# A change to a kernel

A Trainium2 kernel in Tile. Each change is traced through the code before it is run; then its result is given, and at the end why.

## The inputs

From the reference program:

~~~python
D_MODEL = 1024
BATCH = 1
SEQ = 256
DEPTH = 1
HEAD_DIM = 64
SWA_Q_HEADS = 8
SWA_KV_HEADS = 2
SWA_GROUP = SWA_Q_HEADS // SWA_KV_HEADS
WINDOW = 128
FOX_HEADS = 8
Q_BLOCK = 128
N_EXPERTS = 32
TOP_K = 4
D_FF = D_MODEL
SWIGLU_LIMIT = 7.0
SWIGLU_ALPHA = 1.702
EXPERT_BLOCK = 256
LN_EPS = 1e-5
DEEPNORM_ALPHA = (2.0 * DEPTH) ** 0.25
DEEPNORM_BETA = (8.0 * DEPTH) ** -0.25
SWA_Q_W = SWA_Q_HEADS * HEAD_DIM
SWA_KV_W = SWA_KV_HEADS * HEAD_DIM
FOX_W = FOX_HEADS * HEAD_DIM
IN_SPLITS = (SWA_Q_W, SWA_KV_W, SWA_KV_W, FOX_W, FOX_W, FOX_W, FOX_HEADS, D_MODEL, D_MODEL)
IN_WIDTH = sum(IN_SPLITS)
kernel_name = 'hybrid_swa_sink_fox_moe_deepnorm'
_drawn_inputs = setup_inputs
def setup_inputs(seed: int = 0) -> dict:
    key = jax.random.key(seed)
    ks = jax.random.split(key, 20)
    beta = DEEPNORM_BETA
    def dense(k, shape, fan_in, scale=1.0):
        return jax.random.normal(k, shape, jnp.float32) * (scale * fan_in ** -0.5)
    kin = jax.random.split(ks[0], len(IN_SPLITS))
    in_scales = (1.0, 1.0, beta, 1.0, 1.0, beta, 1.0, 1.0, 1.0)
    w_in = jnp.concatenate([dense(kin[i], (DEPTH, D_MODEL, w), D_MODEL, in_scales[i]) for i, w in enumerate(IN_SPLITS)], axis=-1)
    return {
        'x': jax.random.normal(ks[1], (BATCH, SEQ, D_MODEL), jnp.float32),
        'w_in': w_in,
        'b_forget': 2.0 + 4.0 * jax.random.uniform(ks[2], (DEPTH, FOX_HEADS), jnp.float32),
        'sink': 0.5 * jax.random.normal(ks[3], (DEPTH, SWA_KV_HEADS, SWA_GROUP), jnp.float32),
        'w_proj_swa': dense(ks[4], (DEPTH, SWA_Q_W, D_MODEL), SWA_Q_W, beta),
        'w_proj_fox': dense(ks[5], (DEPTH, FOX_W, D_MODEL), FOX_W, beta),
        'w_out': dense(ks[6], (DEPTH, D_MODEL, D_MODEL), D_MODEL, beta),
        'ln1_g': 1.0 + 0.02 * jax.random.normal(ks[7], (DEPTH, D_MODEL), jnp.float32),
        'ln1_b': 0.02 * jax.random.normal(ks[8], (DEPTH, D_MODEL), jnp.float32),
        'w_router': dense(ks[9], (DEPTH, D_MODEL, N_EXPERTS), D_MODEL),
        'b_router': 0.01 * jax.random.normal(ks[10], (DEPTH, N_EXPERTS), jnp.float32),
        'w_gate_up': dense(ks[11], (DEPTH, N_EXPERTS, D_MODEL, 2 * D_FF), D_MODEL, beta),
        'b_gate_up': 0.01 * jax.random.normal(ks[12], (DEPTH, N_EXPERTS, 2 * D_FF), jnp.float32),
        'w_down': dense(ks[13], (DEPTH, N_EXPERTS, D_FF, D_MODEL), D_FF, beta),
        'b_down': 0.01 * jax.random.normal(ks[14], (DEPTH, N_EXPERTS, D_MODEL), jnp.float32),
        'ln2_g': 1.0 + 0.02 * jax.random.normal(ks[15], (DEPTH, D_MODEL), jnp.float32),
        'ln2_b': 0.02 * jax.random.normal(ks[16], (DEPTH, D_MODEL), jnp.float32),
    }
def setup_inputs(seed=0):
    import zlib
    import numpy as np
    out = dict(_drawn_inputs(seed))
    spreads = {}
    factors = {'b_forget': 41.224,
     'sink': 24.195,
     'b_router': 6.54,
     'b_gate_up': 26.253,
     'b_down': 8.0,
     'ln2_g': 8.11,
     'ln2_b': 8.14}
    for name, (base, spread) in spreads.items():
        noise = np.random.default_rng([zlib.crc32(name.encode()), seed]).standard_normal(out[name].shape)
        drawn = base * np.exp(spread * noise) if base else spread * noise
        out[name] = __import__('jax').numpy.asarray(drawn.astype(out[name].dtype))
    for name, factor in factors.items():
        out[name] = (out[name] * factor).astype(out[name].dtype)
    return out
~~~

## The kernel

This version passes the check below. Parts that the changes do not touch are left out, as marked.

~~~python
import math
from contextlib import ExitStack
import numpy as np
import concourse.bass as bass
import concourse.tile as tile
from concourse import mybir
from concourse.bass import ds
F32 = mybir.dt.float32
F32R = mybir.dt.float32r
I32 = mybir.dt.int32
AF = mybir.ActivationFunctionType
OP = mybir.AluOpType
AX = mybir.AxisListType
ET = mybir.EngineType
PSUM = bass.MemoryType.PSUM
P = 128
D = 1024
T = 256
NE = 32
CAP = 64
NEXTRA = T // CAP - 1
NSLOT = 16
NORM = 8
REST = 14
OVER = 20
SMALL = 32
EPS = 1e-5
ALPHA = 2.0 ** 0.25
BIG = 1.0e30
QA, KA, VA, QF, KF, VF, FL, GA, GF, WIN = 0, 512, 640, 768, 1280, 1792, 2304, 2312, 3336, 4360
def layer(tc, x, w_in, b_forget, sink, w_proj_swa, w_proj_fox, w_out, ln1_g, ln1_b, w_router, b_router,
# ... lines 32 to 35 left out
    pe, act, dve, pool, sp = nc.tensor, nc.scalar, nc.vector, nc.gpsimd, nc.sync
    def row_bcast(ap, n):
        return bass.AP(tensor=ap.tensor, offset=ap.offset, ap=[[0, P], [1, n]])
    with ExitStack() as ctx:
        per = ctx.enter_context(tc.tile_pool(name="per", bufs=1))
        slot_of = [4, 5, 1, 0, 7, 8, 2, 3, 9, 6]
        small = ExitStack()
        slots = {i: small.enter_context(tc.tile_pool(name=f"slot{i}", bufs=1, side="right")) for i in reversed(slot_of[1:] + slot_of[:1])}
        ctx.enter_context(tc.manual_schedule())
        def slot_tile(i, dt=F32):
            return slots[i].tile([P, 4096], dt, name="w", tag="w")
        h_perm = per.tile([P, 2, 8, P], F32, name="h_perm")
        ident = per.tile([P, P], F32, name="ident")
        bT = per.tile([P, 8, 2, NE], F32, name="bT")
        iota_s = per.tile([P, CAP], F32, name="iota_s")
        posm = per.tile([P, 2, NE], F32, name="posm")
        gate = per.tile([P, 2, NE], F32, name="gate")
        novf = per.tile([1, 1], I32, name="novf")
        oexp = per.tile([1, NSLOT], I32, name="oexp")
        ooff = per.tile([P, NSLOT], F32, name="ooff")
        cnt = per.tile([P, NE], F32, name="cnt")
        ones = per.tile([P, P], F32, name="ones")
        eps = per.tile([P, 1], F32, name="eps")
        gcol = per.tile([P, 2, 8], F32, name="gcol")
        warm = per.tile([P, 1], F32, name="warm")
        alpha_i = per.tile([P, P], F32, name="alpha_i")
        top = per.tile([P, 2, 8], F32, name="top")
        mask = per.tile([P, 2, NE], F32, name="mask")
        sel = per.tile([P, 2, 4, NE], F32, name="sel")
        def carve(tl, state, shape):
            n = int(np.prod(shape))
            v = tl[:, state[0]:state[0] + n]
            state[0] += n
            assert state[0] <= 4096
            names = "abcd"[:len(shape)]
            if len(shape) > 1:
                v = v.rearrange("p (" + " ".join(names) + ") -> p " + " ".join(names),
                                **{k: s for k, s in zip(names, shape)})
            return v
        flip = [0]
        def evac(dst, src, scale=None):
            flip[0] ^= 1
            if flip[0]:
                act.activation(dst, src, AF.Copy, scale=1.0 if scale is None else scale)
            elif scale is None:
                dve.tensor_copy(dst, src)
            else:
                dve.tensor_scalar(dst, src, scale, None, op0=OP.mult)
        def busy(pt, n):
            for _ in range(n):
                pe.matmul(pt, ones, ones, start=True, stop=True)
        def table(func):
            act.activation(warm, eps, func)
        def split(hi, lo, src):
            act.activation(hi, src, AF.Copy)
            dve.tensor_tensor(lo, src, hi.bitcast(F32), op=OP.subtract)
        items = [("G", 0, q) for q in range(4)]
        for e in range(1, NE):
            items += [("G", e, q) for q in range(4)] + [("D", e - 1, q) for q in range(2)]
        items += [("D", NE - 1, q) for q in range(2)]
        where, nxt, used, big = {}, [0], [0], []
        def fetch(kind, e, q, r, n=1, steps=1):
            src, m = (w_gate_up, 2) if kind == "G" else (w_down, 4)
            src = src[e].rearrange("a (p c) n -> p (a c) n", c=8)[:, m * q:m * q + m * n, :]
            dst, k = r.rearrange("p (c n) -> p c n", c=m * n), m * n // steps
            for i in range(0, m * n, k):
                sp.dma_start(dst[:, i:i + k], src[:, i:i + k])
        def fetch_last(r):
            src, dst = w_down[NE - 1].rearrange("(p c) n -> p c n", c=8), r.rearrange("p (c n) -> p c n", c=8)
            for c0 in (0, 2, 4):
                sp.dma_start(dst[:, c0:c0 + 2], src[:, c0:c0 + 2])
            for k, c0, c1 in ((0, 6, 8), (1, 6, 7), (1, 7, 8)):
                ks = slice(512 * k, 512 * k + 512)
                sp.dma_start(dst[:, c0:c1, ks], src[:, c0:c1, ks])
        def big_tile():
            return big[(nxt[0] - 2) // 2 % 5].tile([P, 2 * 4096], F32, name="ww", tag="ww")
        def load_next(n=1):
            for _ in range(n):
                i = nxt[0]
                kind, e, q = items[i]
                if i < SMALL:
                    r = extra.tile([P, 4096], F32, name="w") if i == 10 else slot_tile(slot_of[(i - (i > 10)) % 10])
                    where[kind, e, q] = r
                    fetch(kind, slice(e, e + 1), q, r)
                    nxt[0] += 1
                    continue
                r = big_tile()
                where[kind, e] = r
                for a in range(2):
                    where[kind, e, q + a] = r[:, 4096 * a:4096 * a + 4096]
                if i + 2 < len(items):
                    fetch(kind, slice(e, e + 1), q, r, 2, 4 if i + 8 >= len(items) else 2 if i + 26 >= len(items) else 1)
                else:
                    fetch_last(r)
                nxt[0] += 2
        def refill(n, keep=0):
            used[0] += n
            while nxt[0] < len(items):
                i = nxt[0] + (nxt[0] >= SMALL)
                if i - (11 if i < 21 else 10) >= used[0] - keep:
                    break
                if nxt[0] >= SMALL and not big:
                    if used[0] < SMALL:
                        break
                    extra_ctx.close()
                    small.close()
                    for u in reversed(range(5)):
                        big.append(ctx.enter_context(tc.tile_pool(name=f"two{u}", bufs=1, side="right")))
                    big.reverse()
                load_next()
# ... lines 146 to 160 left out
        with tc.tile_pool(name="hd", bufs=1) as hd:
            x_sb = hd.tile([P, 2, D], F32, name="x_sb")
            for t in range(2):
                sp.dma_start(x_sb[:, t], x[t * P:(t + 1) * P])
            tri = hd.tile([P, P], F32, name="tri")
            wr = hd.tile([P, 8, NE], F32, name="wr")
            brt = hd.tile([P, NE], F32, name="brt")
            lnr = hd.tile([16, P], F32, name="lnr")
            SUBS = [[(KA, 128)], [(VA, 128), (FL, 8)], [(QA, 128), (QA + 256, 128)], [(QA + 128, 128), (QA + 384, 128)]]
# ... lines 170 to 172 left out
            def load_in(i):
                r = waits[i % 3 if i < 12 else i % 2]
                n = sum(m for _, m in SUBS[i])
                raws[i] = []
                o = 0
                for n0, m in SUBS[i]:
                    dst = r[:, 8 * o:8 * (o + m)].rearrange("p (c n) -> p c n", n=m)
                    sp.dma_start(dst, w_in_v[:, :, n0:n0 + m])
                    raws[i].append(dst)
                    o += m
            p2_ctx = ExitStack()
            with ExitStack() as at_ctx:
                at_pool = ExitStack()
                at = at_pool.enter_context(tc.tile_pool(name="at", bufs=1))
                pjp = at_ctx.enter_context(tc.tile_pool(name="pj", bufs=2, space=PSUM))
                scp = at_ctx.enter_context(tc.tile_pool(name="sc", bufs=3, space=PSUM))
                tpp = at_ctx.enter_context(tc.tile_pool(name="tp", bufs=3, space=PSUM))
# ... lines 190 to 199 left out
                bfb = at.tile([P, 8], F32, name="bfb")
                sp.dma_start(bfb, row_bcast(b_forget, 8))
                snk = at.tile([P, 8], F32, name="snk")
                sp.dma_start(snk, row_bcast(sink, 8))
                dve.tensor_scalar(tri, jp, 0.0, None, op0=OP.is_ge)
                neg1 = at.tile([P, P], F32R, name="neg1")
                act.activation(neg1, ones, AF.Copy, scale=-1.0)
                odd = at.tile([P, 2], F32, name="odd")
# ... lines 208 to 210 left out
                v = at.tile([P, 2, 640], F32, name="v")
                cau = at.tile([P, 2, P], F32, name="cau")
                swa = at.tile([P, 3, P], F32, name="swa")
# ... lines 214 to 223 left out
                LF = at.tile([P, 2, 2, P], F32, name="S", bufs=2)
                pool.memset(LF, 0.0)
                x_v = x_sb.rearrange("p t (i c) -> p t c i", c=8)
                def turn_x(t, c0):
                    pt = (tpp if t else pjp).tile([P, 4, P], F32, name="tp" if t else "pj")
                    for c in range(4):
                        pe.transpose(pt[:, c, :], x_v[:, t, c0 + c, :], ident)
                    cs = slice(c0, c0 + 4)
                    split(xh[:, cs, t * P:(t + 1) * P], xl[:, cs, t * P:(t + 1) * P], pt)
                hls = {}
                def split_in(i, parts=(0, 1)):
                    if i >= len(SUBS):
                        return
# ... lines 237 to 253 left out
                def projT(i, dst, scale=None):
                    hi, lo = hls[i]
                    n = hi.shape[2] // P
                    pt = pjp.tile([P, 2, T], F32, name="pj")
                    for j in range(n):
                        cs = slice(j * P, (j + 1) * P)
                        for c in range(8):
                            pe.matmul(pt[:, j, :], hi[:, c, cs], xh[:, c, :], start=c == 0, stop=False)
                            pe.matmul(pt[:, j, :], hi[:, c, cs], xl[:, c, :], start=False, stop=False)
                            pe.matmul(pt[:, j, :], lo[:, c, cs], xh[:, c, :], start=False, stop=c == 7)
                    evac(dst, pt if n > 1 else pt[:, 0], scale)
                def projN(i, dst):
                    hi, lo = hls[i]
                    n = hi.shape[2]
                    pt = pjp.tile([P, 2, 256], F32, name="pj")
                    for t in range(2):
                        ts = slice(t * P, (t + 1) * P)
                        for c in range(8):
                            pe.matmul(pt[:, t, :n], xh[:, c, ts], hi[:, c, :], start=c == 0 and t == 0, stop=False)
                            pe.matmul(pt[:, t, :n], xh[:, c, ts], lo[:, c, :], start=False, stop=False)
                            pe.matmul(pt[:, t, :n], xl[:, c, ts], hi[:, c, :], start=False, stop=c == 7 and t == 1)
                    for d, c0, c1 in dst:
                        evac(d, pt[:, :, c0:c1])
                fl = at.tile([P, 2, 8], F32, name="fl")
                idle = scp.tile([P, 384], F32, name="sc")[:, :P]
# ... lines 279 to 291 left out
                lf = at.tile([P, 2, 8], F32, name="lf")
                z, az, e1, u1, ln_u, d1, m1 = [at.tile([P, 2, 8], F32, name=f"lf{i}") for i in range(7)]
# ... lines 294 to 309 left out
                cum = at.tile([P, 2, 384], F32R, name="cum")
                cq = at.tile([P, 2, 8], F32, name="cq")
                def cums():
                    pt = tpp.tile([P, 2, T], F32, name="tp")
# ... lines 314 to 317 left out
                    hi = at.tile([P, 2, T], F32R, name="S", bufs=2)
                    act.activation(hi, pt, AF.Copy)
                    even = hi.bitcast(F32)
                    lo = at.tile([P, 2, T], F32, name="PT")
# ... lines 322 to 326 left out
                    pq = tpp.tile([P, 2, 8], F32, name="tp")
# ... lines 328 to 335 left out
                nsnk = at.tile([P, 8], F32, name="nsnk")
                dve.tensor_scalar(nsnk, snk, -1.0, None, op0=OP.mult)
                st, PTs = {}, {}
                PTb.append(at.tile([P, 2, 384], F32, name="PT"))
                def scores(i):
# ... lines 341 to 343 left out
                    sc = [scp.tile([P, 384], F32, name="sc") for _ in range(2)]
# ... lines 345 to 354 left out
                    S = at.tile([P, 2, 384], F32, name="S", bufs=2)
                    mx = at.tile([P, 2, 2], F32, name="mx", bufs=2)
                    sm = at.tile([P, 2, 2], F32, name="sm", bufs=2)
# ... lines 358 to 377 left out
                    if not fox:
                        es = at.tile([P, 2, 2], F32, name="es", bufs=2)
# ... lines 380 to 388 left out
                def transposes(i):
                    S, PT = st[i], PTb[i % 2]
                    for s in range(2):
                        pt = tpp.tile([P, 384], F32, name="tp")
                        for b in range(3):
                            pe.transpose(pt[:, b * P:(b + 1) * P], S[:, s, b * P:(b + 1) * P], ident)
                        act.activation(PT[:, s], pt, AF.Copy)
                    PTs[i] = PT
                def pv(i):
                    fox, j = divmod(i, 4)
                    PT = PTs[i]
                    yt = tpp.tile([P, T], F32, name="tp")
                    for b, (o0, o1, c0) in enumerate(((0, 256, 0), (128, 256, 256))):
                        for s in range(2):
                            vc = 128 + 64 * (2 * j + s) if fox else 64 * s
                            pe.matmul(yt[64 * s:64 * s + 64, o0:o1], v[:, b, vc:vc + 64],
                                      PT[:, s, c0:c0 + o1 - o0], start=b == 0, stop=b == 1)
                    split(yh[:, fox, j], yl[:, fox, j], yt)
                hl, more2 = {}, []
                def split_u(u):
# ... lines 409 to 418 left out
                    else:
                        w_r = p2.tile([P, 2, 512], F32R, name="w_r", bufs=5)
# ... lines 421 to 424 left out
                for i in range(10):
# ... lines 426 to 437 left out
                    if i == 0:
                        pt = tpp.tile([P, 8, 2 * NE], F32, name="tp")
# ... lines 440 to 460 left out
                    if i == 8:
                        at_pool.close()
                        p2 = p2_ctx.enter_context(tc.tile_pool(name="p2", bufs=1))
# ... lines 464 to 471 left out
            xp = ctx.enter_context(tc.tile_pool(name="xp", bufs=2, space=PSUM))
            gp = ctx.enter_context(tc.tile_pool(name="gp", bufs=2, space=PSUM))
            accp = ctx.enter_context(tc.tile_pool(name="acc", bufs=1, space=PSUM))
            def acc_tiles():
                return [[accp.tile([P, 512], F32, name=f"acc{t}{k}") for k in range(2)] for t in range(2)]
            wb = hd.tile([P, 8, NE], F32, name="wb")
            gnat = hd.tile([P, 2, 8], F32, name="gnat")
            sums = hd.tile([P, 2, NE], F32, name="sums")
            lower = acc_tiles()
            banks = {(0, n0): lower[n0 // 2][n0 % 2] for n0 in range(4)}
            for i in range(2):
                banks[1, i] = gp.tile([P, 512], F32, name="G")
                banks[1, 2 + i] = xp.tile([P, 512], F32, name="X")
            def mix_lo(n0):
                ns = slice(2 * n0, 2 * n0 + 2)
                dve.tensor_tensor(xl[:, ns], raw_f[:, ns], xh[:, ns].bitcast(F32), op=OP.subtract)
# ... lines 488 to 514 left out
            mv = hd.tile([P, 2, 2], F32, name="mv")
            stt = [hd.tile([P, 2, 6], F32, name=f"stt{t}") for t in range(2)]
            rs = hd.tile([P, 2], F32, name="rs")
            nm = hd.tile([P, 2], F32, name="nm")
            OH0 = hd.tile([P, 2, 2, CAP], F32, name="OH0")
            tix = hd.tile([P, 2, 8], mybir.dt.uint32, name="tix")
            iota_e = hd.tile([P, NE], F32, name="iota_e")
            lgN = hd.tile([P, 2, NE], F32, name="lgN")
            shf = hd.tile([P, 2, NE], F32, name="shf")
            pool.iota(iota_e, pattern=[[1, NE]], base=0, channel_multiplier=0, allow_small_or_imprecise_dtypes=True)
            def out_proj(c, t, k):
                ts = slice(t * P, (t + 1) * P)
                hi, lo = hl[16 + 2 * c + k]
                for a, w in ((xh, hi), (xh, lo), (xl, hi)):
                    pe.matmul(po[t][k], a[:, c, ts], w, start=c == 0 and a is xh and w is hi, stop=c == 7 and a is xl)
            def residual(t, k):
                ks = slice(512 * k, 512 * k + 512)
                dve.scalar_tensor_tensor(r[:, t, ks], r[:, t, ks], ALPHA, po[t][k], op0=OP.mult, op1=OP.add)
                dve.bn_stats(stt[t][:, k], r[:, t, ks])
                if k:
                    dve.bn_aggr(mv[:, t], stt[t])
                    act.activation(rs[:, t:t + 1], mv[:, t, 1:2], AF.Sqrt, bias=eps)
            def shift(t):
                dve.reciprocal(rs[:, t:t + 1], rs[:, t:t + 1])
                dve.scalar_tensor_tensor(nm[:, t:t + 1], mv[:, t, 0:1], -1.0, rs[:, t:t + 1], op0=OP.mult, op1=OP.mult)
                dve.scalar_tensor_tensor(shf[:, t], sums[:, 0], nm[:, t:t + 1], sums[:, 1], op0=OP.mult, op1=OP.add)
            def normed(t):
                for k in range(2):
                    act.activation(h_perm[:, t].rearrange("p c i -> p i c")[:, 64 * k:64 * k + 64],
                                   r[:, t, 512 * k:512 * k + 512].rearrange("p (i c) -> p i c", c=8),
                                   AF.Identity, bias=nm[:, t:t + 1], scale=rs[:, t:t + 1])
            hT = {}
            def turn(t, k, eng):
                pt = gp.tile([P, 4, P], F32, name="G")
                for c in range(4):
                    pe.transpose(pt[:, c, :], r[:, t, (4 * k + c) * P:(4 * k + c + 1) * P], ident)
                hT[t, k] = p2.tile([P, 4, P], F32, name="hT", bufs=2)
                if eng is act:
                    act.activation(hT[t, k], pt, AF.Copy)
                else:
                    dve.tensor_copy(hT[t, k], pt)
            lg = {}
            def logits(t, k):
                if k == 0:
                    lg[t] = accp.tile([P, NE], F32, name="acc00")
                for c in range(4):
                    pe.matmul(lg[t], hT[t, k][:, c, :], wr[:, 4 * k + c, :], start=k + c == 0, stop=k == 1 and c == 3)
            def choice(t):
                dve.scalar_tensor_tensor(lgN[:, t], lg[t], rs[:, t:t + 1], shf[:, t], op0=OP.mult, op1=OP.add)
                dve.max(top[:, t], lgN[:, t])
                dve.max_index(tix[:, t], top[:, t], lgN[:, t])
                shp = [P, 4, NE]
                dve.tensor_tensor(sel[:, t], iota_e[:, None, :].to_broadcast(shp),
                                  tix[:, t, :4, None].to_broadcast(shp), op=OP.is_equal)
                dve.tensor_reduce(mask[:, t], sel[:, t].rearrange("p k e -> p e k"), axis=AX.X, op=OP.add)
            def positions(t, pause=None):
                pt = accp.tile([P, NE], F32, name="acc01")
                if t:
                    pe.matmul(pt, ones, mask[:, 0], start=True, stop=False)
                if pause:
                    pause(3)
                pe.matmul(pt, tri, mask[:, t], start=not t, stop=True)
                if pause:
                    pause(2)
                dve.tensor_mul(posm[:, t], pt, mask[:, t])
                dve.tensor_tensor(OH0[:, t], iota_s[:, None, :].to_broadcast([P, 2, CAP]),
                                  posm[:, t, 0:2, None].to_broadcast([P, 2, CAP]), op=OP.is_equal)
            def gather0(t, h):
                for c in range(4):
                    pe.matmul(pg[h][:, c, :], h_perm[:, t, 4 * h + c, :], OH0[:, t].rearrange("p a s -> p (a s)"),
                              start=t == 0 and c == 0, stop=t == 1 and c == 3)
            for c in range(4):
# ... lines 587 to 590 left out
                if c == 0:
                    pt = gp.tile([P, 16], F32, name="G")
# ... lines 593 to 598 left out
                if c == 2:
                    pt = gp.tile([P, 2 * NE], F32, name="G")
# ... lines 601 to 628 left out
            pg = [xp.tile([P, 4, 2 * CAP], F32, name="X") for _ in range(2)]
# ... lines 630 to 639 left out
            idle = accp.tile([P, P], F32, name="acc10")
# ... lines 641 to 647 left out
            extra = extra_ctx.enter_context(tc.tile_pool(name="extra", bufs=1, side="right"))
            load_next()
        with tc.tile_pool(name="mo", bufs=1) as mo:
            rows = mo.tile([NE + 1, D], F32, name="rows")
            act.dma_start(rows[0:1], ln1_g)
            act.dma_start(rows[NE:], ln1_b)
            mo.tile([P, 8, P], F32, name="G_sb")
            for _ in range(2):
                mo.tile([P, 4, 2, CAP], F32, name="tb", bufs=2)
            xTs, GTs, aTs, Ds = {}, {}, {}, {}
            NB = NEXTRA * NE
            lst = mo.tile([P, 2, NSLOT], F32, name="lst")
            def overflow_list():
                w = mo.tile([P, 5, NB], F32, name="aT", bufs=2)
                incl, ovf, hit, num = w[:, 0], w[:, 1], w[:, 2], w[:, 3:5]
                nth = mo.tile([P, 1], F32, name="nth")
                found = mo.tile([P, 2], F32, name="found")
                pool.iota(nth, pattern=[[0, 1]], base=1, channel_multiplier=1, allow_small_or_imprecise_dtypes=True)
                pool.iota(num[:, 0], pattern=[[0, NEXTRA], [1, NE]], base=0, channel_multiplier=0,
                          allow_small_or_imprecise_dtypes=True)
                pool.iota(num[:, 1], pattern=[[CAP, NEXTRA], [0, NE]], base=CAP, channel_multiplier=0,
                          allow_small_or_imprecise_dtypes=True)
                for b in range(NEXTRA):
                    dve.tensor_scalar(ovf[:, NE * b:NE * b + NE], cnt, float(CAP * (b + 1)), None, op0=OP.is_gt)
                dve.tensor_tensor_scan(incl, ones[:, :NB], ovf, 0.0, op0=OP.mult, op1=OP.add)
                dve.tensor_copy(novf, incl[0:1, NB - 1:NB])
                dve.scalar_tensor_tensor(hit, incl, nth, ovf, op0=OP.is_equal, op1=OP.mult)
                dve.tensor_mul(num, num, hit[:, None, :].to_broadcast([P, 2, NB]))
                dve.tensor_reduce(found, num, axis=AX.X, op=OP.add)
                shp = [P, 2, NSLOT]
                dve.tensor_tensor(lst, ident[:, None, :NSLOT].to_broadcast(shp), found[:, :, None].to_broadcast(shp),
                                  op=OP.mult)
            def overflow_offsets():
                pt = xp.tile([P, 2, NSLOT], F32, name="X")
                pe.matmul(pt, ones, lst, start=True, stop=True)
                dve.tensor_copy(oexp, pt[0:1, 0])
                act.activation(ooff, pt[:, 1], AF.Copy)
            def onehot(g):
                OH = mo.tile([P, 2, 2, CAP], F32, name="OH")
                shp = [P, 2, 2, CAP]
                dve.tensor_tensor(OH, iota_s[:, None, None, :].to_broadcast(shp),
                                  posm[:, :, 2 * g:2 * g + 2, None].to_broadcast(shp), op=OP.is_equal)
                return OH
            def gather(g, OH, c0):
                if c0 == 0:
                    xTs[g] = mo.tile([P, 8, 2, CAP], F32, name="xTe", bufs=2)
                pt = xp.tile([P, 4, 2 * CAP], F32, name="X")
                for c in range(4):
                    for t in range(2):
                        pe.matmul(pt[:, c, :], h_perm[:, t, c0 + c, :], OH[:, t].rearrange("p a s -> p (a s)"),
                                  start=t == 0, stop=t == 1)
                scaled_out(g, c0, pt)
            def scaled_out(g, c0, pt):
                dst = xTs[g].rearrange("p c a s -> p c (a s)")
                if g > NORM // 2:
                    dve.tensor_copy(dst[:, c0:c0 + 4], pt)
                    return
                for c in range(4):
                    a, b = [gcol[:, k, c0 + c:c0 + c + 1] for k in range(2)]
                    if c % 2:
                        act.activation(dst[:, c0 + c], pt[:, c], AF.Identity, scale=a, bias=b)
                    else:
                        dve.tensor_scalar(dst[:, c0 + c], pt[:, c], a, b, op0=OP.mult, op1=OP.add)
            def weighted(pos, gcol):
                OHg = mo.tile([P, 2, 2, CAP], F32, name="OHg")
                for t in range(2):
                    dve.tensor_scalar(OHg[:, t], iota_s[:, None, :].to_broadcast([P, 2, CAP]), pos[:, t],
                                      gcol[:, t], op0=OP.is_equal, op1=OP.mult)
                return OHg
            def scatter(OHg):
                GT = mo.tile([P, T], F32, name="GT", bufs=2)
                pt = xp.tile([P, T], F32, name="X")
                for t in range(2):
                    pe.transpose(pt[:, t * P:(t + 1) * P], OHg[:, t].rearrange("p k s -> p (k s)"), ident)
                act.activation(GT, pt, AF.Copy)
                return GT
            def up_proj(xT_e, weights):
                G = [gp.tile([P, 512], F32, name="G") for _ in range(2)]
                for c in range(8):
                    if c % 2 == 0:
                        w = weights("G", c // 2).rearrange("p (c n) -> p c n", c=2)
                    for hf in range(2):
                        for k in range(2):
                            n0 = k * 1024 + hf * 512
                            pe.matmul(G[hf][64 * k:64 * k + 64, :], xT_e[:, c, :], w[:, c % 2, n0:n0 + 512],
                                      start=c == 0, stop=c == 7)
                G_sb = mo.tile([P, 8, P], F32, name="G_sb")
                for hf in range(2):
                    dst = G_sb.rearrange("q c p -> q p c")[:, 64 * hf:64 * hf + 64]
                    src = G[hf].rearrange("q (p c) -> q p c", c=8)
                    if hf:
                        dve.tensor_copy(dst, src)
                    else:
                        act.activation(dst, src, AF.Copy)
                return G_sb
            def swiglu(G_sb, bias):
                aT = mo.tile([P, 8, CAP], F32, name="aT", bufs=2)
                for c0 in (0, 4):
                    pt = xp.tile([P, 4, 2, CAP], F32, name="X")
                    for c in range(4):
                        pe.transpose(pt[:, c].rearrange("p k s -> p (k s)"), G_sb[:, c0 + c, :], ident)
                    tb = mo.tile([P, 4, 2, CAP], F32, name="tb", bufs=2)
                    sg = mo.tile([P, 4, CAP], F32, name="sg", bufs=2)
                    dve.tensor_tensor(tb, pt, bias[:, c0:c0 + 4, :, None].to_broadcast([P, 4, 2, CAP]), op=OP.add)
                    dve.tensor_scalar(tb, tb, 7.0, None, op0=OP.min)
                    act.activation(sg, tb[:, :, 0, :], AF.Sigmoid, scale=1.702)
                    dve.tensor_scalar(tb[:, :, 1, :], tb[:, :, 1, :], -7.0, 1.0, op0=OP.max, op1=OP.add)
                    dve.tensor_mul(tb[:, :, 1, :], tb[:, :, 1, :], tb[:, :, 0, :])
                    dve.tensor_mul(aT[:, c0:c0 + 4], tb[:, :, 1, :], sg)
                return aT
            def down(aT, weights):
                pt = xp.tile([P, 512], F32, name="X")
                for c in range(8):
                    if c % 4 == 0:
                        w = weights("D", c // 4).rearrange("p (c n) -> p c n", c=4)
                    for k in range(2):
                        pe.matmul(pt[64 * k:64 * k + 64, :], aT[:, c, :], w[:, c % 4, k * 512:(k + 1) * 512],
                                  start=c == 0, stop=c == 7)
                return pt
            def halves(pt):
                D_sb = mo.tile([P, 512], F32, name="D_sb")
                act.activation(D_sb[:, :256], pt[:, :256], AF.Copy)
                dve.tensor_copy(D_sb[:, 256:], pt[:, 256:])
                return D_sb
            def combine(GT, D_sb, first=False):
                for t in range(2):
                    for k in range(2):
                        r = slice(64 * k, 64 * k + 64)
                        pe.matmul(acc[t][k], GT[r, t * P:(t + 1) * P], D_sb[r, :], start=first, stop=False)
            def overflow():
                w2 = big_tile()
                ws = [w2[:, 4096 * i:4096 * i + 4096] for i in range(2)]
                with tc.For_i(0, n_ov, 1) as i:
                    e = nc.values_load(oexp[0:1, ds(i, 1)], engines=(ET.SP, ET.DVE), min_val=0, max_val=NE - 1)
                    def weights(kind, q):
                        fetch(kind, ds(e, 1), q, ws[q % 2])
                        return ws[q % 2]
                    pos = mo.tile([P, 2, 1], F32, name="opos")
                    gcol = mo.tile([P, 2, 1], F32, name="ogate")
                    bcol = mo.tile([P, 8, 2], F32, name="obias")
                    dve.tensor_tensor(pos, posm[:, :, ds(e, 1)], ooff[:, None, ds(i, 1)].to_broadcast([P, 2, 1]),
                                      op=OP.subtract)
                    dve.tensor_copy(gcol, gate[:, :, ds(e, 1)])
                    dve.tensor_copy(bcol[:, :, :, None], bT[:, :, :, ds(e, 1)])
                    OH = mo.tile([P, 2, CAP], F32, name="sg", bufs=2)
                    xT_e = mo.tile([P, 8, P], F32, name="G_sb")[:, :, :CAP]
                    for t in range(2):
                        dve.tensor_scalar(OH[:, t], iota_s, pos[:, t], None, op0=OP.is_equal)
                    pt = xp.tile([P, 8, CAP], F32, name="X")
                    for c in range(8):
                        for t in range(2):
                            pe.matmul(pt[:, c, :], h_perm[:, t, c, :], OH[:, t], start=t == 0, stop=t == 1)
                    dve.tensor_copy(xT_e, pt)
                    aT = swiglu(up_proj(xT_e, weights), bcol)
                    GT = scatter(weighted(pos, gcol))
                    combine(GT, halves(down(aT, weights)))
            def row_over(a, k):
                pt = xp.tile([P, 512], F32, name="X")
                pe.matmul(pt, ones[NE * a:NE * a + 1, :], rows[NE * a:NE * a + 1, 512 * k:512 * k + 512],
                          start=True, stop=True)
                return pt
            def affine():
                for a, op in ((0, OP.mult), (1, OP.add)):
                    for k in range(2):
                        pt = row_over(a, k).rearrange("p (i c) -> p c i", c=8)
                        for t in range(2):
                            h = h_perm[:, t, :, 64 * k:64 * k + 64]
                            dve.tensor_tensor(h, h, pt, op=op)
            xTs[0] = mo.tile([P, 8, 2, CAP], F32, name="xTe", bufs=2)
            for h in range(2):
                scaled_out(0, 4 * h, pg[h])
            gx = mo.tile([P, 2, 4], F32, name="gx")
            gs = mo.tile([P, 2], F32, name="gs")
            for t in range(2):
                dve.tensor_scalar(gx[:, t], top[:, t, :4], top[:, t, 0:1], None, op0=OP.subtract)
                act.activation(gx[:, t], gx[:, t], AF.Exp, accum_out=gs[:, t:t + 1])
            table(AF.Sigmoid)
            dve.reciprocal(gs, gs)
            for t in range(2):
                dve.tensor_scalar(gx[:, t], gx[:, t], gs[:, t:t + 1], None, op0=OP.mult)
                dve.tensor_mul(sel[:, t], sel[:, t], gx[:, t, :, None].to_broadcast([P, 4, NE]))
                dve.tensor_reduce(gate[:, t], sel[:, t].rearrange("p k e -> p e k"), axis=AX.X, op=OP.add)
            last = NE - 1
            hv = h_perm.rearrange("p t c i -> p t i c")
            for e in range(NE):
                g = e // 2
                OHg = weighted(posm[:, :, e:e + 1], gate[:, :, e:e + 1])
                if e % 2 == 0 and e + 2 <= last:
                    OH = onehot(g + 1)
                G_sb = up_proj(xTs[g][:, :, e % 2, :], lambda kind, q: where[kind, e, q])
                refill(4, 2 if e == OVER else 0)
                if e > 1 and e != OVER + 1:
                    combine(GTs[e - 2], Ds[e - 2], e == 2)
                if e == NORM:
                    affine()
                    b_dn = mo.tile([NE, D], F32, name="rows")
                    act.dma_start(b_dn, b_down[0])
                if e == REST + 2:
                    gb = ctx.enter_context(tc.tile_pool(name="late", bufs=1, side="right")).tile([P, 2, D], F32, name="gb")
                    for a in range(2):
                        for k in range(2):
                            act.activation(gb[:, a, 512 * k:512 * k + 512], row_over(a, k), AF.Copy)
                if e == REST:
                    pt = xp.tile([P, T], F32, name="X")
                    for t in range(2):
                        pe.transpose(pt[:NE, t * P:(t + 1) * P], gate[:, t], ident)
                    gateT = mo.tile([NE, T], F32, name="sg", bufs=2)
                    act.activation(gateT, pt[:NE], AF.Copy)
                    for t in range(2):
                        for k in range(2):
                            pe.matmul(acc[t][k], alpha_i, hv[:, t, 64 * k:64 * k + 64, :], start=False, stop=False)
                    for t in range(2):
                        for k in range(2):
                            pe.matmul(acc[t][k], gateT[:, t * P:(t + 1) * P], b_dn[:, k * 512:(k + 1) * 512],
                                      start=False, stop=False)
                    rows = mo.tile([NE + 1, D], F32, name="rows")
                    act.dma_start(rows[0:1], ln2_g)
                    act.dma_start(rows[NE:], ln2_b)
                GTs[e] = scatter(OHg)
                if 2 * (g + 1) <= last:
                    gather(g + 1, OH, 4 * (e % 2))
                aTs[e] = swiglu(G_sb, bT[:, :, :, e])
                if e == last:
                    table(AF.Sqrt)
                if e:
                    pt = down(aTs[e - 1], lambda kind, q: where[kind, e - 1, q])
                    refill(2, 2 if e == OVER else 0)
                    Ds[e - 1] = halves(pt)
                if e == 0:
                    pt = xp.tile([P, NE], F32, name="X")
                    for t in range(2):
                        pe.matmul(pt, ones, mask[:, t], start=t == 0, stop=t == 1)
                    act.activation(cnt, pt, AF.Copy)
                    overflow_list()
                if e == OVER:
                    overflow_offsets()
                    combine(GTs[e - 1], Ds[e - 1])
                    n_ov = nc.values_load(novf, min_val=0, max_val=NSLOT - 1)
                    with tc.If(n_ov > 0):
                        overflow()
                    refill(0)
            y = big_tile()[:, :2 * D].rearrange("p (t n) -> p t n", t=2)
            mv = mo.tile([P, 2, 2], F32, name="mv2")
            rs = mo.tile([P, 2], F32, name="rs2")
            nm = mo.tile([P, 1], F32, name="nm2")
            stt = mo.tile([P, 2, 2, 6], F32, name="stt2")
            cs = [slice(512 * k, 512 * k + 512) for k in range(2)]
            def stats(t, k):
                dve.bn_stats(stt[:, t, k], acc[t][k])
                if k == 1:
                    dve.bn_aggr(mv[:, t], stt[:, t])
                    act.activation(rs[:, t:t + 1], mv[:, t, 1:2], AF.Sqrt, bias=eps)
            wv = where["D", last].rearrange("p (c n) -> p c n", c=8)
            pt = [xp.tile([P, 256], F32, name="X") for _ in range(2)]
            def last_down(k, c0, c1):
                for c in range(c0, c1):
                    for j in range(2):
                        n0 = 512 * k + 256 * j
                        pe.matmul(pt[k][64 * j:64 * j + 64], aTs[last][:, c, :], wv[:, c, n0:n0 + 256],
                                  start=c == 0, stop=c == 7)
            def last_combine(k):
                D2 = mo.tile([P, 512], F32, name="tb", bufs=2)
                for r in (slice(0, 64), slice(64, P)):
                    act.activation(D2[r, :256], pt[k][:64], AF.Copy)
                    dve.tensor_copy(D2[r, 256:], pt[k][64:])
                for t in range(2):
                    r = slice(64 * t, 64 * t + 64)
                    pe.matmul(acc[t][k], GTs[last][r, t * P:(t + 1) * P], D2[r], start=False, stop=True)
                for t in range(2):
                    stats(t, k)
            for c in (0, 2, 4):
                for k in range(2):
                    last_down(k, c, c + 2)
                if c == 0:
                    combine(GTs[last - 1], Ds[last - 1])
            last_down(0, 6, 8)
            last_down(1, 6, 7)
            last_combine(0)
            last_down(1, 7, 8)
            last_combine(1)
            def scaled(t, k):
                dve.scalar_tensor_tensor(y[:, t, cs[k]], acc[t][k], mv[:, t, 0:1], gb[:, 0, cs[k]],
                                         op0=OP.subtract, op1=OP.mult)
            def shifted(t, k):
                dve.scalar_tensor_tensor(y[:, t, cs[k]], y[:, t, cs[k]], rs[:, t:t + 1], gb[:, 1, cs[k]],
                                         op0=OP.mult, op1=OP.add)
                sp.dma_start(out[t * P:(t + 1) * P, cs[k]], y[:, t, cs[k]])
            dve.reciprocal(rs[:, 0:1], rs[:, 0:1])
            dve.scalar_tensor_tensor(nm, mv[:, 0, 0:1], -1.0, rs[:, 0:1], op0=OP.mult, op1=OP.mult)
            act.activation(y[:, 0, cs[1]], acc[0][1], AF.Identity, bias=nm, scale=rs[:, 0:1])
            for a, op in ((0, OP.mult), (1, OP.add)):
                pool.tensor_tensor(y[:, 0, cs[1]], y[:, 0, cs[1]], gb[:, a, cs[1]], op=op)
            scaled(0, 0)
            dve.reciprocal(rs[:, 1:2], rs[:, 1:2])
            shifted(0, 0)
            for k in range(2):
                scaled(1, k)
                shifted(1, k)
            act.dma_start(out[0:P, cs[1]], y[:, 0, cs[1]])
_INS = ['x', 'w_in', 'b_forget', 'sink', 'w_proj_swa', 'w_proj_fox', 'w_out', 'ln1_g', 'ln1_b', 'w_router', 'b_router',
        'w_gate_up', 'b_gate_up', 'w_down', 'b_down', 'ln2_g', 'ln2_b']
_OUTS = [((1, T, D), 'float32')]
def kernel(**inputs):
# ... lines 951 to 954 left out
    from concourse.bass_utils import run_bass_kernel_spmd as _run
    nc = _bacc.Bacc("TRN2", target_bir_lowering=False, num_devices=1, dynamic_dma_scratch_size=1024)
    arrays, args = {}, []
    for name in _INS:
        a = _np.ascontiguousarray(inputs[name])
        arrays[f"in_{name}_dram"] = a
        args.append(nc.dram_tensor(f"in_{name}_dram", a.shape, _mybir.dt.from_np(a.dtype), kind="ExternalInput").ap())
    for i, (shape, dtype) in enumerate(_OUTS):
        dt = _mybir.dt.from_np(_np.dtype(dtype))
        args.append(nc.dram_tensor(f"out_{i}_dram", shape, dt, kind="ExternalOutput").ap())
# ... lines 965 to 969 left out
~~~

## The check

Each version is built for the chip and then run in the instruction-level simulator with its race detector on. The run must end, and the outputs must be finite and agree with the reference within bounds. A version can fail by a data race, a semaphore race, a deadlock, NaN or inf, wrong values, a read of memory that it has not written, or a refusal by the build. The simulator fills memory that was never written with NaN and refuses most reads of bytes that still belong to an earlier tile. Tile gives a tile its slot at its first write; tiles of one tag take their slots in the order in which the code first writes them, while other ready work may be reordered; a deadlock over slots is found when the kernel is built.

## Change 1, to the kernel above

~~~diff
--- before.py
+++ after.py
@@ -94,12 +94,13 @@
             items += [("G", e, q) for q in range(4)] + [("D", e - 1, q) for q in range(2)]
         items += [("D", NE - 1, q) for q in range(2)]
         where, nxt, used, big = {}, [0], [0], []
-        def fetch(kind, e, q, r, n=1, steps=1):
+        def fetch(kind, e, q, r, n=1, *parts):
             src, m = (w_gate_up, 2) if kind == "G" else (w_down, 4)
             src = src[e].rearrange("a (p c) n -> p (a c) n", c=8)[:, m * q:m * q + m * n, :]
-            dst, k = r.rearrange("p (c n) -> p c n", c=m * n), m * n // steps
-            for i in range(0, m * n, k):
-                sp.dma_start(dst[:, i:i + k], src[:, i:i + k])
+            dst, i, unit = r.rearrange("p (c n) -> p c n", c=m * n), 0, m * n // max(sum(parts), 1)
+            for k in parts or (1,):
+                sp.dma_start(dst[:, i:i + k * unit], src[:, i:i + k * unit])
+                i += k * unit
         def fetch_last(r):
             src, dst = w_down[NE - 1].rearrange("(p c) n -> p c n", c=8), r.rearrange("p (c n) -> p c n", c=8)
             for c0 in (0, 2, 4):
@@ -120,11 +121,12 @@
                     nxt[0] += 1
                     continue
                 r = big_tile()
+                steps = {-6: (1, 1, 2), -4: (1, 1, 1, 1)}
                 where[kind, e] = r
                 for a in range(2):
                     where[kind, e, q + a] = r[:, 4096 * a:4096 * a + 4096]
                 if i + 2 < len(items):
-                    fetch(kind, slice(e, e + 1), q, r, 2, 4 if i + 8 >= len(items) else 2 if i + 26 >= len(items) else 1)
+                    fetch(kind, slice(e, e + 1), q, r, 2, *steps.get(i - len(items), (1,)))
                 else:
                     fetch_last(r)
                 nxt[0] += 2
@@ -721,9 +723,11 @@
                     pe.transpose(pt[:, t * P:(t + 1) * P], OHg[:, t].rearrange("p k s -> p (k s)"), ident)
                 act.activation(GT, pt, AF.Copy)
                 return GT
-            def up_proj(xT_e, weights):
+            def up_proj(xT_e, weights, beside=None):
                 G = [gp.tile([P, 512], F32, name="G") for _ in range(2)]
                 for c in range(8):
+                    if c == 6 and beside:
+                        beside()
                     if c % 2 == 0:
                         w = weights("G", c // 2).rearrange("p (c n) -> p c n", c=2)
                     for hf in range(2):
@@ -834,10 +838,15 @@
                 OHg = weighted(posm[:, :, e:e + 1], gate[:, :, e:e + 1])
                 if e % 2 == 0 and e + 2 <= last:
                     OH = onehot(g + 1)
-                G_sb = up_proj(xTs[g][:, :, e % 2, :], lambda kind, q: where[kind, e, q])
+                def others():
+                    if e > 1 and e != OVER + 1:
+                        combine(GTs[e - 2], Ds[e - 2], e == 2)
+                    if e == last:
+                        GTs[e] = scatter(OHg)
+                G_sb = up_proj(xTs[g][:, :, e % 2, :], lambda kind, q: where[kind, e, q], others if e == last else None)
                 refill(4, 2 if e == OVER else 0)
-                if e > 1 and e != OVER + 1:
-                    combine(GTs[e - 2], Ds[e - 2], e == 2)
+                if e < last:
+                    others()
                 if e == NORM:
                     affine()
                     b_dn = mo.tile([NE, D], F32, name="rows")
@@ -863,7 +872,8 @@
                     rows = mo.tile([NE + 1, D], F32, name="rows")
                     act.dma_start(rows[0:1], ln2_g)
                     act.dma_start(rows[NE:], ln2_b)
-                GTs[e] = scatter(OHg)
+                if e < last:
+                    GTs[e] = scatter(OHg)
                 if 2 * (g + 1) <= last:
                     gather(g + 1, OH, 4 * (e % 2))
                 aTs[e] = swiglu(G_sb, bT[:, :, :, e])
@@ -886,17 +896,12 @@
                     with tc.If(n_ov > 0):
                         overflow()
                     refill(0)
-            y = big_tile()[:, :2 * D].rearrange("p (t n) -> p t n", t=2)
+            free = big_tile()
+            y, shifted = [free[:, 2 * D * i:2 * D * i + 2 * D].rearrange("p (t n) -> p t n", t=2) for i in range(2)]
             mv = mo.tile([P, 2, 2], F32, name="mv2")
             rs = mo.tile([P, 2], F32, name="rs2")
-            nm = mo.tile([P, 1], F32, name="nm2")
             stt = mo.tile([P, 2, 2, 6], F32, name="stt2")
             cs = [slice(512 * k, 512 * k + 512) for k in range(2)]
-            def stats(t, k):
-                dve.bn_stats(stt[:, t, k], acc[t][k])
-                if k == 1:
-                    dve.bn_aggr(mv[:, t], stt[:, t])
-                    act.activation(rs[:, t:t + 1], mv[:, t, 1:2], AF.Sqrt, bias=eps)
             wv = where["D", last].rearrange("p (c n) -> p c n", c=8)
             pt = [xp.tile([P, 256], F32, name="X") for _ in range(2)]
             def last_down(k, c0, c1):
@@ -906,15 +911,23 @@
                         pe.matmul(pt[k][64 * j:64 * j + 64], aTs[last][:, c, :], wv[:, c, n0:n0 + 256],
                                   start=c == 0, stop=c == 7)
             def last_combine(k):
-                D2 = mo.tile([P, 512], F32, name="tb", bufs=2)
-                for r in (slice(0, 64), slice(64, P)):
-                    act.activation(D2[r, :256], pt[k][:64], AF.Copy)
-                    dve.tensor_copy(D2[r, 256:], pt[k][64:])
-                for t in range(2):
-                    r = slice(64 * t, 64 * t + 64)
-                    pe.matmul(acc[t][k], GTs[last][r, t * P:(t + 1) * P], D2[r], start=False, stop=True)
-                for t in range(2):
-                    stats(t, k)
+                D2 = mo.tile([P, 256], F32, name="tb", bufs=2)
+                act.activation(D2[:, :128], pt[k][:, :128], AF.Copy)
+                dve.tensor_copy(D2[:, 128:], pt[k][:, 128:])
+                for t, j in ((0, 0), (1, 1), (1, 0), (0, 1)):
+                    r = slice(64 * j, 64 * j + 64)
+                    pe.matmul(acc[t][k][:, 256 * j:256 * j + 256], GTs[last][r, t * P:(t + 1) * P], D2[r],
+                              start=False, stop=True)
+            def stats(t, k):
+                dve.bn_stats(stt[:, t, k], acc[t][k])
+                if k == 1:
+                    dve.bn_aggr(mv[:, t], stt[:, t])
+                    act.activation(rs[:, t:t + 1], mv[:, t, 1:2], AF.Sqrt, bias=eps)
+            def scaled(t, k):
+                dve.scalar_tensor_tensor(shifted[:, t, cs[k]], acc[t][k], mv[:, t, 0:1], gb[:, 0, cs[k]],
+                                         op0=OP.subtract, op1=OP.mult)
+            def store(t, k):
+                sp.dma_start(out[t * P:(t + 1) * P, cs[k]], y[:, t, cs[k]])
             for c in (0, 2, 4):
                 for k in range(2):
                     last_down(k, c, c + 2)
@@ -922,28 +935,39 @@
                     combine(GTs[last - 1], Ds[last - 1])
             last_down(0, 6, 8)
             last_down(1, 6, 7)
-            last_combine(0)
             last_down(1, 7, 8)
-            last_combine(1)
-            def scaled(t, k):
-                dve.scalar_tensor_tensor(y[:, t, cs[k]], acc[t][k], mv[:, t, 0:1], gb[:, 0, cs[k]],
-                                         op0=OP.subtract, op1=OP.mult)
-            def shifted(t, k):
-                dve.scalar_tensor_tensor(y[:, t, cs[k]], y[:, t, cs[k]], rs[:, t:t + 1], gb[:, 1, cs[k]],
-                                         op0=OP.mult, op1=OP.add)
-                sp.dma_start(out[t * P:(t + 1) * P, cs[k]], y[:, t, cs[k]])
-            dve.reciprocal(rs[:, 0:1], rs[:, 0:1])
-            dve.scalar_tensor_tensor(nm, mv[:, 0, 0:1], -1.0, rs[:, 0:1], op0=OP.mult, op1=OP.mult)
-            act.activation(y[:, 0, cs[1]], acc[0][1], AF.Identity, bias=nm, scale=rs[:, 0:1])
-            for a, op in ((0, OP.mult), (1, OP.add)):
-                pool.tensor_tensor(y[:, 0, cs[1]], y[:, 0, cs[1]], gb[:, a, cs[1]], op=op)
+            for k in range(2):
+                last_combine(k)
+                if k == 0:
+                    for t in range(2):
+                        stats(t, 0)
+            base = {}
+            for t, k in ((0, 0), (0, 1), (1, 0)):
+                base[t, k] = xp.tile([P, 512], F32, name="X") if t else gp.tile([P, 512], F32, name="G")
+                pe.matmul(base[t, k], ones[NE:NE + 1, :], rows[NE:NE + 1, cs[k]], start=True, stop=False)
+            diag = {}
+            def inverse(t):
+                dve.reciprocal(rs[:, t:t + 1], rs[:, t:t + 1])
+                diag[t] = mo.tile([P, P], F32, name="sg", bufs=2)
+                dve.tensor_scalar(diag[t], ident, rs[:, t:t + 1], None, op0=OP.mult)
+            def by_pe(t, k):
+                pe.matmul(base[t, k], diag[t], shifted[:, t, cs[k]], start=False, stop=True)
+                act.activation(y[:, t, cs[k]], base[t, k], AF.Copy)
+                store(t, k)
+            stats(0, 1)
             scaled(0, 0)
-            dve.reciprocal(rs[:, 1:2], rs[:, 1:2])
-            shifted(0, 0)
-            for k in range(2):
-                scaled(1, k)
-                shifted(1, k)
-            act.dma_start(out[0:P, cs[1]], y[:, 0, cs[1]])
+            inverse(0)
+            by_pe(0, 0)
+            stats(1, 1)
+            scaled(0, 1)
+            by_pe(0, 1)
+            inverse(1)
+            scaled(1, 0)
+            by_pe(1, 0)
+            scaled(1, 1)
+            dve.scalar_tensor_tensor(y[:, 1, cs[1]], shifted[:, 1, cs[1]], rs[:, 1:2], gb[:, 1, cs[1]],
+                                     op0=OP.mult, op1=OP.add)
+            store(1, 1)
 _INS = ['x', 'w_in', 'b_forget', 'sink', 'w_proj_swa', 'w_proj_fox', 'w_out', 'ln1_g', 'ln1_b', 'w_router', 'b_router',
         'w_gate_up', 'b_gate_up', 'w_down', 'b_down', 'ln2_g', 'ln2_b']
 _OUTS = [((1, T, D), 'float32')]
~~~

### Trace

1. Hunks in order.
- `fetch`: `steps` becomes `*parts`; DMA chunk sizes into `w`/`ww` tiles.
- `load_next`: `steps` keyed by `i - len(items)`.
- `up_proj`: hook `beside` at `c == 6`.
- Expert loop: at `e == last`, `combine(29)` and `scatter` run inside `up_proj`; tags G, X, GT, OHg, banks `acc`.
- Tail: `y` and `shifted` share one `ww` tile; `nm2` goes.
- `last_combine`: `D2` [P,256], four matmuls on `acc[t][k]` column halves, row tiles `j`.
- Final norm: `base` in G/X, `diag` in tag sg, reads `rows[NE]`, stores on `sp`.

2. `fetch` coverage. `len(items)` = 4 + 31·6 + 2 = 192. Indices 184–187 are G31, 188–189 D30, 190–191 D31.
- Small call: `parts=()`, `unit = m`, one DMA of `m` rows.
- `i=184`: `(1,)`, unit 4, rows 0:4.
- `i=186` (−6, G, m·n=4): unit 1, rows 0:1, 1:2, 2:4.
- `i=188` (−4, D, m·n=8): unit 2, four chunks to row 8.
- `i=190`: `fetch_last`.
Every row is written once. The overflow call `fetch(kind, ds(e, 1), q, ws[q % 2])` takes the empty-parts path.

3. `others()` inside `up_proj` at e=31. `G[0]`, `G[1]` hold open groups in the two `gp` banks. `combine` writes the `acc` banks and `scatter` an X bank, so no `start=True` touches G. X slots: `down(29)`'s `pt` was released by `halves` in iteration 30. GT (bufs 2) holds 29 and 30; `combine(GTs[29], ...)` precedes `scatter`, so slot 29 is free for `GTs[31]`. `OHg` is written before `up_proj`. D_sb (bufs 1): `Ds[29]` is read before `halves` makes `Ds[30]`. For e<31 the order is as before. No cycle arises.

4. Big tiles. Pool index is `(nxt-2)//2 % 5`: i=182→0, 184→1, 186→2, 188→3, 190→4, `free` at nxt=192→0. Pool 0 held D29, last read in iteration 30. `y` is columns 0:2048 and `shifted` 2048:4096 of 8192. `shifted[:, t, cs[k]]` is written by `scaled(t, k)` before each reader: (0,0), (0,1), (1,0) before `by_pe`, (1,1) before the last `scalar_tensor_tensor`. All four `y` quarters are written before `store`.

5. Values in `last_combine`. `pt[k][64j:64j+64]` holds output columns 512k+256j…+256 for 64 slots. `D2` copies all 128 partitions × 256 columns unchanged. `OHg` repeats the one-hot over its `k` axis, so `GT` rows 0:64 and 64:128 are equal. `acc[t][k][:, 256j:256j+256] += GT[r_j]ᵀ·D2[r_j]` is the right quarter. With `start=False` the bits stay set from `combine(..., first=True)`, so each matmul adds. `stop=True` twice per bank changes nothing on the chip; the Trainium skill, page PSUM — Partial Sum Buffer, says `last_mm` has no observable effect. Whether the builder rejects a `start=False` matmul after a `stop=True` on other columns, the Trainium skill does not say.

6. Row tiles per bank in `last_combine(0)`. The loop `for t, j in ((0, 0), (1, 1), (1, 0), (0, 1))` issues on PE:
- M1: bank acc00, columns 0:256, operands at partitions 0:64, row tile 0.
- M2: bank acc10, columns 256:512, row tile 64.
- M3: bank acc10, columns 0:256, row tile 0.
- M4: bank acc00, columns 256:512, row tile 64.
Each output spans all 128 partitions, so all four quadrants. Does one bank get writes from two row tiles with nothing between them? M2 and M3 are neighbours in the queue, write bank acc10 and use different row tiles. M1 and M4 write bank acc00 from different row tiles too, with M2 and M3 between them in the queue.

7. What the earlier code did. The removed loop sent row tile `t` to `acc[t][k]`, one matmul per bank. `combine` sends row tile `k` to `acc[t][k]`, again one row tile per bank. Cross-tile pairs existed across calls: `combine(30)` wrote acc10 from row tile 0 and the old `last_combine(0)` from row tile 64. Between them lay full-row `last_down` matmuls and a wait for `D2`, copied from `pt[0]`, which those later matmuls finish. Since matmuls complete in program order, that chain orders the pair through semaphores. The new pair has no such chain.

8. Is there any wait between M2 and M3? Both read `D2`, written by one ACT and one DVE copy over all partitions, so M1 already waits for both. M2 and M3 write disjoint columns. Tile gives two TensorE instructions queue order only, which does not suffice across row tiles. The Trainium skill, page TensorE: Matmul & The Clock Gate, states that matmuls in distinct row groups run concurrently, starting about 4 ns apart. The PSUM page states that two row tiles of one tiling mode writing one bank × quadrant raise the collision error at four or more fp32 columns; these have 256. In-order start and end does not remove the overlap. M3 may queue behind M1 on row tile 0 and M2 runs alongside M1, but no semaphore separates M2's end from M3's start. The finding is an unordered same-bank pair, repeated for k=1 on acc11 and acc01.

9. `base` slots. G: `G[0]`, `G[1]` of `up_proj(31)` were released by the `G_sb` copies, so `base[0,0]` and `base[0,1]` fit. X holds `pt[0]`, `pt[1]`; `base[1,0]` waits for `pt[0]`, read in `last_combine(0)`, earlier in program order. No deadlock forms.

10. `base` contents. `rows[NE:]` holds `ln2_b` from the DMA at e=14, and no later tile takes tag rows. The operands at partition 32 with K=1 match `row_over(1, k)`. The seed has `start=True` over 128 partitions × 512 columns; `by_pe` adds `diag·shifted` = rs·(acc−mean)·g, giving the norm plus bias. The seed uses row tile 32 and `by_pe` the full array on the same bank. `by_pe(0,0)` waits on `diag[0]`, which follows `stats(0,1)`, which waits only on `last_combine(1)`, issued before the seeds. The full-array matmul overlaps the seed's rows and is separated by a long DVE/ACT chain, so this pair is a lesser risk.

11. `diag` and statistics. Tag sg has two slots, both released by `swiglu(31)`; [P,P] fp32 is 512 B, below the 1024 B already in the tag. `rs[:, t]` is written by the Sqrt in `stats(t,1)` before `inverse(t)`; `mv[:, 1]` before `scaled(1, 0)`. Each DVE instruction has at most one PSUM tensor input. The ACT and DVE copies out of `pt[k]` share bank and quadrants; they are different engines within one tensor, which Tile serializes. The removed GpSimd ops and `act.dma_start` take no needed wait with them.

12. Weighing. Coverage, slots and arithmetic close. A remaining fault is step 8: M2/M3 on acc10, two row tiles in one bank with only queue order, present in every schedule of the tail. The doubled `stop=True` (step 5) is an unproven build risk and the seed pair (step 10) comes later. The forecast is a PSUM bank conflict reported as a race in `last_combine(0)`.

Verdict before the run: it fails with a data race (chance of passing: 35 in 100).

### Result

The version failed with a data race.

~~~text
PsumBankConflict: PSUM bank conflict (core 0): PE WRITE(acc10_2217) and the earlier PE WRITE(acc10_2217) both use PSUM bank 6, partitions 0-31, and nothing orders them: the earlier instruction is PE instruction #3610 and engine PE is only synchronized with PE instructions through #3604. PSUM collision: two Tensor Engine matmuls from different row tiles (stationary operands at SBUF partitions 64 and 0, tiling mode 64x128) write the same PSUM bank quadrant (partitions 0-127 and 0-127) without ordering. The PE array runs different row tiles of one tiling mode concurrently; on trn2 this is NRT error 1004 (PSUM_COLLISION) at 4 or more fp32 columns per matmul and silently wrong sums at 1-2 columns.
Prior Instruction I-6199 :  PE Matmult out=[dt.float32@acc10_2217_set+256:[[512, 128], [1, 256]]] in=[dt.float32@tb_6195_set+16384:[[256, 64], [1, 256]], dt.float32@GT_6089_set+16512:[[256, 64], [1, 128]]] start_tensor_calc=False stop_tensor_calc=True tile_size=(64, 128) tile_position=(64, 0) 
Current Instruction I-6200 :  PE Matmult out=[dt.float32@acc10_2217_set:[[512, 128], [1, 256]]] in=[dt.float32@tb_6195_set:[[256, 64], [1, 256]], dt.float32@GT_6089_set+128:[[256, 64], [1, 128]]] start_tensor_calc=False stop_tensor_calc=True tile_size=(64, 128) tile_position=(0, 0) 
~~~

## Trying a fix

Steps 6 and 8 found this fault. Prior I-6199, PE #3610, writes acc10 from SBUF partition 64; current I-6200 writes it from partition 0. PE synchronisation reaches only #3604. Both use tiling mode 64x128, hence the bank 6 conflict.

~~~diff
--- before.py
+++ after.py
@@ -912,11 +912,11 @@
                                   start=c == 0, stop=c == 7)
             def last_combine(k):
-                D2 = mo.tile([P, 256], F32, name="tb", bufs=2)
-                act.activation(D2[:, :128], pt[k][:, :128], AF.Copy)
-                dve.tensor_copy(D2[:, 128:], pt[k][:, 128:])
-                for t, j in ((0, 0), (1, 1), (1, 0), (0, 1)):
-                    r = slice(64 * j, 64 * j + 64)
-                    pe.matmul(acc[t][k][:, 256 * j:256 * j + 256], GTs[last][r, t * P:(t + 1) * P], D2[r],
-                              start=False, stop=True)
+                D2 = mo.tile([P, 512], F32, name="tb", bufs=2)
+                pool.memset(D2[:64, 256:], 0.0)
+                pool.memset(D2[64:, :256], 0.0)
+                act.activation(D2[:64, :256], pt[k][:64], AF.Copy)
+                dve.tensor_copy(D2[64:, 256:], pt[k][64:])
+                for t in range(2):
+                    pe.matmul(acc[t][k], GTs[last][:, t * P:(t + 1) * P], D2, start=False, stop=True)
             def stats(t, k):
                 dve.bn_stats(stt[:, t, k], acc[t][k])
~~~

Each acc[t][k] now gets one full-row matmul per last_combine, so no pair of row tiles remains there. The zero blocks keep each 64-row half on its own 256 columns. D2 fills the 2048 bytes the tb tag already has. The risks are the checker's view of a full-row write after combine(30), though the alpha_i matmuls already follow such writes, and the untested seed and by_pe pairs or a hidden fault in the tail. Chance of passing: 84 in 100.

The patched version passed the check.

The run confirms that the conflict is gone and the outputs agree; the patched version was not run on a chip. The patch cures the fault: each bank gets one full-row matmul per `last_combine`. It gives up the column split, two 64-row matmuls side by side, and adds two GpSimd memsets to each `last_combine`. The `base` seed at partition 32 and the full-array `by_pe` stay as they were, and no run tested that pair alone.

## Why change 1 failed

The Trainium skill, page PSUM — Partial Sum Buffer, gives the rule: different row tiles of one tiling mode must not write one bank × quadrant unsynchronised, and at four or more fp32 columns a chip raises error 1004. These matmuls have 256 columns, so a chip is exposed too. Before the change, the later matmul of each cross-tile pair waited on copies of `pt[k]`, which matmuls issued after `combine` produce.

The trace in hindsight. Steps 6 and 8 decided it, and they hold. The indices recount (192 items, 186 and 188, pool 0 for `free`).

The twin pairs on acc00, acc11 and acc01 follow from the code but were not reported.

Step 5's doubt is settled for the build, which accepted the doubled `stop=True`; the patched version has one `stop=True` matmul per bank there. Step 10's chain starts at matmuls issued before the seeds, so it does not order the seed before `by_pe`. That pair stands unchanged in the patched version. The checker accepts it, which settles nothing about the chip.

To carry over. When a change splits or reorders matmuls that use only some rows of the array, list the bank, the quadrants and the operands' start partition for each one. Writes from two different row tiles of one tiling mode to one PSUM bank and quadrant need a wait or an explicit drain that orders the second after the first, even on disjoint columns.
